# FFN operand forms split into two tile families, a reordered last gate/up chunk, and early loading of the first down-projection activations

A Trainium2 kernel in Tile, reviewed for correctness before it was run.

## The reference

~~~python
import math
import jax, jax.numpy as jnp
from jax import lax
import numpy as np
D_MODEL = 2048
BATCH = 1
SEQ = 512
DEPTH = 1
EPS = 1e-6
D_PLE = 256
RET_WIDTH = D_MODEL // 2
RET_HEAD_DIM = 128
RET_HEADS = RET_WIDTH // RET_HEAD_DIM
RET_CHUNK = 128
ROPE_BASE = 10000.0
SSD_WIDTH = D_MODEL - RET_WIDTH
SSD_HEAD_DIM = 64
SSD_HEADS = SSD_WIDTH // SSD_HEAD_DIM
SSD_GROUPS = 2
SSD_HEADS_PER_GROUP = SSD_HEADS // SSD_GROUPS
SSD_STATE = 128
SSD_CONV = 5
SSD_CHUNK = 128
SSD_CONV_DIM = SSD_WIDTH + 2 * SSD_GROUPS * SSD_STATE
D_MIX = RET_WIDTH + SSD_WIDTH
D_FF = (11 * D_MODEL) // 4
FFN_CONV = 3
OFF_Q = 0
OFF_K = OFF_Q + RET_WIDTH
OFF_V = OFF_K + RET_WIDTH
OFF_G = OFF_V + RET_WIDTH
OFF_Z = OFF_G + RET_WIDTH
OFF_XBC = OFF_Z + SSD_WIDTH
OFF_DT = OFF_XBC + SSD_CONV_DIM
N_IN = OFF_DT + 2 * SSD_HEADS
kernel_name = 'hybrid_retention_ssd_encoder_layer'
def rmsnorm(t, w):
    tf = t.astype(jnp.float32)
    y = tf * lax.rsqrt(jnp.mean(tf * tf, axis=-1, keepdims=True) + EPS)
    return (y * w.astype(jnp.float32)).astype(t.dtype)
def rotary(t, positions):
    half = t.shape[-1] // 2
    inv_freq = ROPE_BASE ** (-jnp.arange(half, dtype=jnp.float32) / half)
    ang = positions.astype(jnp.float32)[..., None] * inv_freq
    cos = jnp.cos(ang)[:, :, None, :].astype(t.dtype)
    sin = jnp.sin(ang)[:, :, None, :].astype(t.dtype)
    t1, t2 = t[..., :half], t[..., half:]
    return jnp.concatenate([t1 * cos - t2 * sin, t1 * sin + t2 * cos], axis=-1)
def depthwise_conv(t, w, b):
    pad = w.shape[0] // 2
    y = lax.conv_general_dilated(t, w[:, None, :].astype(t.dtype), window_strides=(1,),
                                 padding=[(pad, pad)], dimension_numbers=('NWC', 'WIO', 'NWC'),
                                 feature_group_count=t.shape[-1])
    return y + b.astype(t.dtype)
def bidir_retention(q, k, v):
    b, L, H, dk = q.shape
    dv = v.shape[-1]
    C = RET_CHUNK
    n = L // C
    dt = q.dtype
    hh = jnp.arange(H, dtype=jnp.float32)
    lf = jnp.log1p(-jnp.exp2(-5.0 - hh))
    lb = jnp.log1p(-jnp.exp2(-5.5 - hh))
    idx = jnp.arange(C, dtype=jnp.float32)
    dist = idx[:, None] - idx[None, :]
    adist = jnp.abs(dist)
    mask = jnp.where(dist >= 0, jnp.exp(lf[:, None, None] * adist),
                     jnp.exp(lb[:, None, None] * adist)).astype(dt)
    q = q.reshape(b, n, C, H, dk)
    k = k.reshape(b, n, C, H, dk)
    v = v.reshape(b, n, C, H, dv)
    s = jnp.einsum('bnihd,bnjhd->bnhij', q, k) * mask
    intra = jnp.einsum('bnhij,bnjhv->bnihv', s, v)
    k_f = jnp.exp(lf[None, :] * (C - 1.0 - idx)[:, None]).astype(dt)
    k_b = jnp.exp(lb[None, :] * idx[:, None]).astype(dt)
    q_f = jnp.exp(lf[None, :] * (idx + 1.0)[:, None]).astype(dt)
    q_b = jnp.exp(lb[None, :] * (C - idx)[:, None]).astype(dt)
    dec_f = jnp.exp(lf * C).astype(dt)[:, None, None]
    dec_b = jnp.exp(lb * C).astype(dt)[:, None, None]
    kv_f = jnp.einsum('bnjhd,jh,bnjhv->nbhdv', k, k_f, v)
    kv_b = jnp.einsum('bnjhd,jh,bnjhv->nbhdv', k, k_b, v)
    def step_f(r, kv):
        return r * dec_f + kv, r
    def step_b(r, kv):
        return r * dec_b + kv, r
    r0 = jnp.zeros((b, H, dk, dv), dt)
    _, r_f = lax.scan(step_f, r0, kv_f)
    _, r_b = lax.scan(step_b, r0, kv_b, reverse=True)
    inter = (jnp.einsum('bnihd,ih,nbhdv->bnihv', q, q_f, r_f)
             + jnp.einsum('bnihd,ih,nbhdv->bnihv', q, q_b, r_b))
    return (intra + inter).reshape(b, L, H, dv)
def retention_group(proj, positions, norm_w):
    b, L, _ = proj.shape
    shp = (b, L, RET_HEADS, RET_HEAD_DIM)
    q = rotary(proj[..., OFF_Q:OFF_K].reshape(shp), positions)
    k = rotary(proj[..., OFF_K:OFF_V].reshape(shp), positions) * (RET_HEAD_DIM ** -0.5)
    v = proj[..., OFF_V:OFF_G].reshape(shp)
    g = proj[..., OFF_G:OFF_Z]
    o = bidir_retention(q, k, v)
    o = rmsnorm(o, norm_w.reshape(RET_HEADS, RET_HEAD_DIM)).reshape(b, L, RET_WIDTH)
    return jax.nn.silu(g) * o
def ssd_scan(x, dt, a, bm, cm):
    b, L, G, E, P = x.shape
    N = bm.shape[-1]
    Q = SSD_CHUNK
    c = L // Q
    x = x.reshape(b, c, Q, G, E, P)
    dt = dt.reshape(b, c, Q, G, E)
    bm = bm.reshape(b, c, Q, G, N)
    cm = cm.reshape(b, c, Q, G, N)
    xdt = x * dt[..., None]
    a_cs = jnp.cumsum(jnp.moveaxis(dt.astype(jnp.float32) * a, 2, -1), axis=-1)
    seg = a_cs[..., :, None] - a_cs[..., None, :]
    tril = jnp.tril(jnp.ones((Q, Q), dtype=bool))
    lmat = jnp.exp(jnp.where(tril, seg, -jnp.inf)).astype(x.dtype)
    cb = jnp.einsum('bclgn,bcsgn->bcgls', cm, bm)
    y_diag = jnp.einsum('bcgls,bcgels,bcsgep->bclgep', cb, lmat, xdt)
    decay_states = jnp.exp(a_cs[..., -1:] - a_cs).astype(x.dtype)
    states = jnp.einsum('bcsgn,bcges,bcsgep->cbgepn', bm, decay_states, xdt)
    chunk_decay = jnp.moveaxis(jnp.exp(a_cs[..., -1]).astype(x.dtype), 1, 0)[..., None, None]
    def step(h, inp):
        st, dec = inp
        return h * dec + st, h
    _, h_in = lax.scan(step, jnp.zeros_like(states[0]), (states, chunk_decay))
    y_off = jnp.einsum('bclgn,cbgepn,bcgel->bclgep', cm, h_in, jnp.exp(a_cs).astype(x.dtype))
    return (y_diag + y_off).astype(x.dtype).reshape(b, L, G, E, P)
def ssd_group(proj, conv_w, conv_b, dt_bias, a_log, d_skip, norm_w):
    b, L, _ = proj.shape
    G, E, P, N = SSD_GROUPS, SSD_HEADS_PER_GROUP, SSD_HEAD_DIM, SSD_STATE
    z = proj[..., OFF_Z:OFF_XBC]
    xbc = jax.nn.silu(depthwise_conv(proj[..., OFF_XBC:OFF_DT], conv_w, conv_b))
    xs = xbc[..., :SSD_WIDTH].reshape(b, L, G, E, P)
    bm = xbc[..., SSD_WIDTH:SSD_WIDTH + G * N].reshape(b, L, G, N)
    cm = xbc[..., SSD_WIDTH + G * N:].reshape(b, L, G, N)
    dt_raw = proj[..., OFF_DT:N_IN]
    dt_f = jax.nn.softplus(dt_raw[..., :SSD_HEADS] + dt_bias[0]).reshape(b, L, G, E)
    dt_b = jax.nn.softplus(dt_raw[..., SSD_HEADS:] + dt_bias[1]).reshape(b, L, G, E)
    a_f = -jnp.exp(a_log[0].astype(jnp.float32)).reshape(G, E)
    a_b = -jnp.exp(a_log[1].astype(jnp.float32)).reshape(G, E)
    y_f = ssd_scan(xs, dt_f, a_f, bm, cm)
    y_b = jnp.flip(ssd_scan(jnp.flip(xs, 1), jnp.flip(dt_b, 1), a_b,
                            jnp.flip(bm, 1), jnp.flip(cm, 1)), 1)
    y_self = jnp.einsum('blgn,blgn->blg', cm, bm)[..., None, None] * dt_b[..., None] * xs
    y = y_f + y_b - y_self + d_skip.reshape(G, E)[..., None] * xs
    y = (y.reshape(b, L, SSD_WIDTH) * jax.nn.silu(z)).reshape(b, L, G, SSD_WIDTH // G)
    return rmsnorm(y, norm_w.reshape(G, SSD_WIDTH // G)).reshape(b, L, SSD_WIDTH)
def conv_glu_ffn(h, w_gate, w_up, conv_w, conv_b, w_down):
    gate = depthwise_conv(h @ w_gate, conv_w, conv_b)
    return (jax.nn.gelu(gate, approximate=True) * (h @ w_up)) @ w_down
def setup_inputs(seed: int = 0) -> dict:
    key = jax.random.key(seed)
    ks = iter(jax.random.split(key, 32))
    def nrm(shape, scale):
        return jax.random.normal(next(ks), shape, jnp.float32) * scale
    def gain(shape):
        return 1.0 + nrm(shape, 0.02)
    x = nrm((BATCH, SEQ, D_MODEL), 1.0)
    p = nrm((DEPTH, BATCH, SEQ, D_PLE), 1.0)
    positions = (jnp.arange(SEQ, dtype=jnp.int32)[None, :]
                 + jax.random.randint(next(ks), (BATCH, 1), 0, 1024, dtype=jnp.int32))
    u = jax.random.uniform(next(ks), (DEPTH, 2, SSD_HEADS), jnp.float32)
    dt0 = jnp.exp(u * (math.log(0.1) - math.log(0.001)) + math.log(0.001))
    ssd_dt_bias = dt0 + jnp.log(-jnp.expm1(-dt0))
    ssd_a_log = jnp.log(jax.random.uniform(next(ks), (DEPTH, 2, SSD_HEADS), jnp.float32, 1.0, 16.0))
    return {
        'x': x,
        'p': p,
        'positions': positions,
        'norm_mix_w': gain((DEPTH, D_MODEL)),
        'w_in': nrm((DEPTH, D_MODEL, N_IN), D_MODEL ** -0.5),
        'ret_norm_w': gain((DEPTH, RET_WIDTH)),
        'ssd_conv_w': nrm((DEPTH, SSD_CONV, SSD_CONV_DIM), SSD_CONV ** -0.5),
        'ssd_conv_b': nrm((DEPTH, SSD_CONV_DIM), 0.02),
        'ssd_dt_bias': ssd_dt_bias,
        'ssd_a_log': ssd_a_log,
        'ssd_d': 1.0 + nrm((DEPTH, SSD_HEADS), 0.1),
        'ssd_norm_w': gain((DEPTH, SSD_WIDTH)),
        'w_out': nrm((DEPTH, D_MIX, D_MODEL), D_MIX ** -0.5),
        'norm_ffn_w': gain((DEPTH, D_MODEL)),
        'ffn_w_gate': nrm((DEPTH, D_MODEL, D_FF), D_MODEL ** -0.5),
        'ffn_w_up': nrm((DEPTH, D_MODEL, D_FF), D_MODEL ** -0.5),
        'ffn_conv_w': nrm((DEPTH, FFN_CONV, D_FF), FFN_CONV ** -0.5),
        'ffn_conv_b': nrm((DEPTH, D_FF), 0.02),
        'ffn_w_down': nrm((DEPTH, D_FF, D_MODEL), D_FF ** -0.5),
        'ple_norm_w': gain((DEPTH, D_MODEL)),
        'ple_w_gate': nrm((DEPTH, D_MODEL, D_MODEL), D_MODEL ** -0.5),
        'ple_b_gate': nrm((DEPTH, D_MODEL), 0.02),
        'ple_w_proj': nrm((DEPTH, D_PLE, D_MODEL), D_PLE ** -0.5),
        'final_norm_w': gain((D_MODEL,)),
    }
def reference(x, p, positions, norm_mix_w, w_in, ret_norm_w, ssd_conv_w, ssd_conv_b,
              ssd_dt_bias, ssd_a_log, ssd_d, ssd_norm_w, w_out, norm_ffn_w, ffn_w_gate,
              ffn_w_up, ffn_conv_w, ffn_conv_b, ffn_w_down, ple_norm_w, ple_w_gate,
              ple_b_gate, ple_w_proj, final_norm_w):
    h = x
    for i in range(DEPTH):
        hn = rmsnorm(h, norm_mix_w[i])
        proj = hn @ w_in[i]
        ret = retention_group(proj, positions, ret_norm_w[i])
        ssd = ssd_group(proj, ssd_conv_w[i], ssd_conv_b[i], ssd_dt_bias[i], ssd_a_log[i],
                        ssd_d[i], ssd_norm_w[i])
        h = h + jnp.concatenate([ret, ssd], axis=-1) @ w_out[i]
        hn = rmsnorm(h, norm_ffn_w[i])
        h = h + conv_glu_ffn(hn, ffn_w_gate[i], ffn_w_up[i], ffn_conv_w[i], ffn_conv_b[i], ffn_w_down[i])
        gate = jax.nn.sigmoid(rmsnorm(h, ple_norm_w[i]) @ ple_w_gate[i] + ple_b_gate[i])
        h = h + gate * (p[i] @ ple_w_proj[i])
    return rmsnorm(h, final_norm_w)
_first_inputs = setup_inputs
def setup_inputs(seed=0):
    import zlib
    import numpy as np
    out = dict(_first_inputs(seed))
    spreads = {}
    factors = {'ret_norm_w': 8.0,
     'ssd_conv_b': 2.932,
     'ssd_norm_w': 5.133,
     'norm_ffn_w': 4.483,
     'ffn_conv_b': 6.714,
     'ple_norm_w': 8.0,
     'ple_b_gate': 8.0,
     'final_norm_w': 2.876}
    for name, (base, spread) in spreads.items():
        noise = np.random.default_rng([zlib.crc32(name.encode()), seed]).standard_normal(out[name].shape)
        drawn = base * np.exp(spread * noise) if base else spread * noise
        out[name] = __import__('jax').numpy.asarray(drawn.astype(out[name].dtype))
    for name, factor in factors.items():
        out[name] = (out[name] * factor).astype(out[name].dtype)
    return out
_drawn_inputs = setup_inputs
def setup_inputs(seed=0):
    import zlib
    import numpy as np
    out = dict(_drawn_inputs(seed))
    spreads = {}
    factors = {'ret_norm_w': 31.881,
     'ssd_norm_w': 30.226,
     'ple_norm_w': 200.0,
     'ple_b_gate': 200.0,
     'final_norm_w': 23.831,
     'norm_ffn_w': 2.832,
     'ffn_conv_b': 2.74,
     'p': 8.0,
     'ple_w_gate': 8.0,
     'ple_w_proj': 8.0}
    for name, (base, spread) in spreads.items():
        noise = np.random.default_rng([zlib.crc32(name.encode()), seed]).standard_normal(out[name].shape)
        drawn = base * np.exp(spread * noise) if base else spread * noise
        out[name] = __import__('jax').numpy.asarray(drawn.astype(out[name].dtype))
    for name, factor in factors.items():
        out[name] = (out[name] * factor).astype(out[name].dtype)
    return out
~~~

## The kernel before

This version passed the check below.

Parts that the change does not touch are left out, as marked.

~~~python
import math
from collections import deque
from contextlib import ExitStack
import numpy as np
import concourse.bass as bass
import concourse.tile as tile
from concourse import mybir
from concourse._compat import with_exitstack
F32 = mybir.dt.float32
F32R = mybir.dt.float32r
I32 = mybir.dt.int32
AF = mybir.ActivationFunctionType
ALU = mybir.AluOpType
AX = mybir.AxisListType
PSUM = bass.MemoryType.PSUM
DRAM = bass.MemoryType.DRAM
P = 128
T = 512
NB = T // P
D = 2048
KC = D // P
D_FF = 5632
FC = D_FF // P
D_PLE = 256
PC = D_PLE // P
HEADS = 8
GROUPS = 2
HPG = 8
HD = 64
SSD_HEADS = GROUPS * HPG
EPS = 1e-6
RW = 1024
OFF_Q, OFF_K, OFF_V, OFF_G, OFF_Z, OFF_XBC, OFF_DT = 0, 1024, 2048, 3072, 4096, 5120, 6656
CONV_CH = 12
_VEC = {}
_n = 0
for _name, _w in (("norm_mix", KC), ("ret_norm", 8), ("ssd_norm", 8), ("conv_w", 5 * CONV_CH),
                  ("conv_b", CONV_CH), ("norm_ffn", KC), ("fconv_w", 3 * FC), ("fconv_b", FC),
                  ("ple_norm", KC), ("ple_b", KC), ("final", KC)):
    _VEC[_name] = (_n, _w)
    _n += _w
N_VEC = _n
FORMS = range(7)
KP = KC // 2
EARLY = 4
DOWN = [(0, 1), (2, 3), (4, 5), (6, 7), (8, 9), (10,)]
XBC_ORDER = [8, 12, 10, 0, 1, 2, 3, 9, 11, 4, 5, 6, 7]
MASK_W = T + 3 * P
MAGIC = 1.5 * 2.0 ** 23
# ... lines 50 to 64 left out
def layer(ctx: ExitStack, tc: tile.TileContext, xT, pT, pos, w_xbc, w_v, w_z, w_q, w_k, w_g,
          vecs, dtb, alog, dskip, w_out, w_gate, w_up, w_down, w_ple, w_proj, consts, masks, outT):
    nc = tc.nc
    V, S, G, TE = nc.vector, nc.scalar, nc.gpsimd, nc.tensor
    const = ctx.enter_context(tc.tile_pool(name="const", bufs=1))
    smalls = ctx.enter_context(tc.tile_pool(name="smalls", bufs=1))
    wp = ctx.enter_context(tc.tile_pool(name="wp", bufs=3))
    opx = ExitStack()
    op = opx.enter_context(tc.tile_pool(name="op", bufs=1))
    mix = ExitStack()
    rope = mix.enter_context(tc.tile_pool(name="rope", bufs=1))
    mixr = mix.enter_context(tc.tile_pool(name="mixr", bufs=1, side="right"))
    ps = ctx.enter_context(tc.tile_pool(name="ps", bufs=4, space=PSUM))
    dram = ctx.enter_context(tc.tile_pool(name="dram", bufs=1, space=DRAM))
    def mm_bank():
        return ps.tile([P, T], F32, name="mm")
    def mx_bank():
        return ps.tile([P, T], F32, name="mx")
# ... lines 83 to 85 left out
    def tick():
        if queue:
            f = queue.popleft()
            if f is not None:
                f()
    def soon(stages):
# ... lines 92 to 115 left out
    OUT_ORDER = [n for j in range(KP) for n in (j, j + KP)]
    TAIL = OUT_ORDER[-6:]
    for n in OUT_ORDER[:-6]:
        add_chunk(w_out, n)
    for u in range(2):
        for n in TAIL:
            units.append(w_out[n, :, 1024 * u:1024 * (u + 1)])
    for c in range(FC):
        for k in FORMS:
            units.append((c, k))
    for ds in DOWN:
        for u in range(8):
            for d in ds:
                units.append(w_down[d, u])
    for n in range(KC):
# ... lines 131 to 135 left out
    AHEAD = 2
    FETCH = 4
    def parts(n):
        return [slice(1024 // n * j, 1024 // n * (j + 1)) for j in range(n)]
    gu_raw, gu_sum = {}, {}
    gu_pool = [None, None]
    NEEDS = {0: (0,), 1: (1,), 2: (2, 3)}
    def fetch_block(c, b):
        if c >= FC or (c, b) in gu_raw or (c % 2 and gu_pool[0] is None):
            return
        if c % 2:
            r = gu_pool[0].tile([P, 1024], F32, name="rawB", bufs=4)
        else:
            r = wp.tile([P, 1024], F32, name="raw", bufs=4)
        nc.sync.dma_start(r, (w_gate, w_up)[b // 2][c, :, 1024 * (b % 2):1024 * (b % 2 + 1)])
        gu_raw[c, b] = r
    def fetch(i, pieces=1):
        if i >= len(units):
            return
        if isinstance(units[i], tuple):
            for b in NEEDS.get(units[i][1], ()):
                fetch_block(units[i][0], b)
        elif i not in raws:
            r = wp.tile([P, 1024], F32, name="raw", bufs=4)
# ... lines 160 to 162 left out
    def weight_form(c, k):
# ... lines 164 to 171 left out
        if k == 2:
            V.tensor_tensor(w11, w11, w12, op=ALU.add)
            gu_sum[c] = f6 = gu_pool[1].tile([P, 1024], F32, name="wsum", bufs=1)
# ... lines 175 to 185 left out
    def split(i, pool=None, pieces=1):
        if i < len(units) and i not in splits:
            with tc.high_priority():
                if isinstance(units[i], tuple):
                    r = weight_form(*units[i])
                else:
                    fetch(i)
                    r = raws.pop(i)
                if pool:
                    hi = pool.tile([P, 1024], F32R, name=f"whi{i}")
                    lo = pool.tile([P, 1024], F32R, name=f"wlo{i}")
                else:
                    hi = wp.tile([P, 1024], F32R, name="whi", bufs=3)
                    lo = wp.tile([P, 1024], F32R, name="wlo", bufs=3)
                for sl in parts(pieces):
                    S.copy(hi[:, sl], r[:, sl])
                    V.tensor_tensor(lo[:, sl], r[:, sl], hi[:, sl].bitcast(F32), op=ALU.subtract)
                splits[i] = (hi, lo)
                if not pool:
                    ahead = FETCH
                    if i + FETCH < len(units) and isinstance(units[i + FETCH], tuple):
                        ahead = 2 * FETCH
                    for j in range(i + 1, i + ahead + 1):
# ... lines 209 to 219 left out
    vec = const.tile([P, N_VEC], F32, name="vec")
    cst = const.tile([P, 3 * P + 1], F32, name="cst")
    ident, up_tri, lo_tri = cst[:, 0:P], cst[:, P:2 * P], cst[:, 2 * P:3 * P]
    inv_col = cst[:, 3 * P:3 * P + 1]
    def vcol(name, i):
        return vec[:, _VEC[name][0] + i:_VEC[name][0] + i + 1]
    def vall(name):
        a, w = _VEC[name]
        return vec[:, a:a + w]
    ones_r = const.tile([P, P], F32R, name="ones_r")
    ones = ones_r.bitcast(F32)
    fill = const.tile([P, 16], F32, name="fill")
    mhalf = const.tile([P, 16], F32, name="mhalf")
    Rb = const.tile([P, T], F32, name="Rb")
    cosR = rope.tile([P, T], F32, name="cosR")
    sinR = rope.tile([P, T], F32, name="sinR")
    rcol = const.tile([P, NB], F32, name="rcol")
    rhalf = const.tile([P, NB], F32, name="rhalf")
    quad = {}
    def operands(c, src, wcol):
        if c % 4 == 0:
            quad[c // 4] = op.tile([P, 8 * T], F32R, name=f"X{c // 4}").rearrange("p (c n) -> p c n", n=T)
        hi, lo = quad[c // 4][:, 2 * (c % 4)], quad[c // 4][:, 2 * (c % 4) + 1]
        S.activation(hi, src, AF.Copy, scale=wcol)
        V.scalar_tensor_tensor(lo, src, wcol, hi.bitcast(F32), op0=ALU.mult, op1=ALU.subtract)
        return hi, lo
    def half_chunk(bank, xops, u):
        hi, lo = next_unit()
        h3 = hi.rearrange("p (k n) -> p k n", n=P)
        l3 = lo.rearrange("p (k n) -> p k n", n=P)
        for kk in range(8):
            k = u * 8 + kk
# ... lines 252 to 255 left out
    def gemm_chunk(xops):
# ... lines 257 to 259 left out
        return bank
    def ssq_mm(bank, sq, first, last):
        nb = sq.shape[-1] // P
        for b in range(nb):
            TE.matmul(bank[:, b:b + 1], sq[:, b * P:(b + 1) * P], ones[:, 0:1],
                      start=(first and b == 0), stop=(last and b == nb - 1))
    def rstd(dst, ssum, n):
        w = dst.shape[-1]
        t = smalls.tile([P, NB], F32, name="rstd_t", bufs=2)
        V.tensor_scalar(t[:, 0:w], ssum, 1.0 / n, EPS, op0=ALU.mult, op1=ALU.add)
        G.tensor_tensor(dst, t[:, 0:w], mhalf[:, 0:w], op=ALU.pow)
    def diag_tokens(r, pool):
        nb = r.shape[-1]
        rh = smalls.tile([P, NB], F32R, name="bc_rh", bufs=2)[:, 0:nb]
        rl = smalls.tile([P, NB], F32, name="bc_rl", bufs=2)[:, 0:nb]
        dh = pool.tile([P, NB, P], F32R, name="bc_dh")[:, 0:nb]
        dl = pool.tile([P, NB, P], F32R, name="bc_dl")[:, 0:nb]
        idb = ident.unsqueeze(1).broadcast_to([P, nb, P])
        V.tensor_copy(rh, r)
        V.tensor_tensor(dh, idb, rh.bitcast(F32).unsqueeze(2).broadcast_to([P, nb, P]), op=ALU.mult)
        V.tensor_tensor(rl, r, rh.bitcast(F32), op=ALU.subtract)
        V.tensor_tensor(dl, idb, rl.unsqueeze(2).broadcast_to([P, nb, P]), op=ALU.mult)
        return dh, dl
    def bcast_mm(dh, dl):
        w = dh.shape[1] * P
        bank = mx_bank()[:, 0:w]
        TE.matmul(bank, ones_r, dh.rearrange("p b n -> p (b n)"), start=True, stop=False)
        TE.matmul(bank, ones_r, dl.rearrange("p b n -> p (b n)"), start=False, stop=True)
        return bank
    def silu_of_half(dst, uh, th):
        S.activation(th, uh, AF.Tanh)
        V.scalar_tensor_tensor(dst, th, 1.0, uh, op0=ALU.add, op1=ALU.mult)
    class SumSq:
# ... lines 293 to 295 left out
        def add(self, src, on_pool=False):
            if self.acc is None:
                self.acc = sq = self.acc_pool.tile([P, src.shape[-1]], F32, name=self.name)
            else:
                sq = self.pool.tile([P, src.shape[-1]], F32, name="sqp" if on_pool else "sq",
                                    bufs=2 if on_pool else self.bufs)
            if on_pool:
                G.tensor_tensor(sq, src, src, op=ALU.mult)
            else:
                S.activation(sq, src, AF.Square)
            if sq is not self.acc:
                G.tensor_tensor(self.acc, self.acc, sq, op=ALU.add)
    def token_norm(ss, pool, then=None, into=None):
        box = []
        def one():
            bank = mx_bank()
            ssq_mm(bank, ss.acc, True, True)
            rstd(rcol, bank[:, 0:NB], D)
            if into is None:
                box.append(diag_tokens(rcol, pool))
            else:
                V.tensor_tensor(into, ident.unsqueeze(1).broadcast_to([P, NB, P]),
                                rcol.unsqueeze(2).broadcast_to([P, NB, P]), op=ALU.mult)
        def two():
            if into is None:
                bank = bcast_mm(*box[0])
            else:
                bank = mx_bank()
                TE.matmul(bank, ones, into.rearrange("p b n -> p (b n)"), start=True, stop=True)
            S.copy(Rb, bank)
            if then:
                then()
        return [one, two]
    xT_v = xT.rearrange("(c p) t -> c p t", p=P)
    A = mixr.tile([P, NB, 32], F32, name="A")
    nA = mixr.tile([P, NB, 32], F32, name="nA")
    dt_t = mixr.tile([P, NB, 32], F32, name="dt")
    ea = mixr.tile([P, NB, 32], F32, name="ea")
    wst = mixr.tile([P, NB, 32], F32, name="wst")
    dec = mixr.tile([P, NB, 32], F32, name="dec")
    dsk = mixr.tile([P, SSD_HEADS], F32, name="dsk")
    rows_d = dram.tile([32, T], F32, name="rows_d")
    dtb_t = mixr.tile([P, 32], F32, name="dtb")
    alog_t = mixr.tile([P, 32], F32, name="alog")
    with tc.tile_pool(name="start", bufs=1) as st:
        xs = []
        xr = []
        for q in range(8):
            t = st.tile([P, 2, T], F32, name=f"xr{q}")
            xr.append(t)
            xs += [t[:, 0], t[:, 1]]
        nm = mixr.tile([P, KC + 8], F32, name="nm")[:, 0:KC]
        nc.scalar.dma_start(nm, vecs[:, 0:KC])
        V.memset(ones, 1.0)
        V.memset(mhalf, -0.5)
        S.activation(rhalf, mhalf[:, 0:NB], AF.Copy, scale=1.0)
        with tc.high_priority(10000):
            nc.sync.dma_start(xs[0], xT_v[0])
            fetch(0, 2)
# ... lines 355 to 364 left out
        posi = st.tile([P, T], I32, name="posi")
# ... lines 366 to 368 left out
        for c in range(KC):
            xops.append(operands(c, xs[c], nm[:, c:c + 1]))
            if c % 2 == 0 and c < 8:
                split(c // 2, st, 2 if c == 0 else 1)
        for c in range(KC):
            ss.add(xs[c], on_pool=(c % 2 == 0))
# ... lines 375 to 384 left out
    per = mix.enter_context(tc.tile_pool(name="per", bufs=1, reuse_waits="tile"))
    v_t = per.tile([P, NB, RW], F32, name="v")
    y_t = [per.tile([P, NB, T], F32, name=f"y{i}") for i in range(GROUPS)]
    spare = per.tile([P, NB, T], F32, name="spare")
    ssd = ExitStack()
    sp = ssd.enter_context(tc.tile_pool(name="ssd", bufs=2, reuse_waits="tile"))
# ... lines 391 to 438 left out
    def conv_silu(bank, j, out):
        pre = sp.tile([P, T], F32, name="pre", bufs=4)
        acc = sp.tile([P, T], F32, name="cacc", bufs=2)
# ... lines 442 to 450 left out
    BT, CT = {}, {}
    def xbc(i, bank):
        j = XBC_ORDER[i]
        if j >= 8:
            t = sp.tile([P, T], F32, name="Bt" if j < 10 else "Ct", bufs=2)
# ... lines 456 to 458 left out
        xt = sp.tile([P, T], F32, name="xt", bufs=2)
# ... lines 460 to 470 left out
    def ssd_stages(g):
# ... lines 472 to 477 left out
        def prep():
# ... lines 479 to 481 left out
            box["Btok"] = Btok = sp.tile([P, T], F32, name="Btok", bufs=1)
# ... lines 483 to 487 left out
            box["CB"] = CB = sp.tile([P, T], F32, name="CB", bufs=1)
            S.copy(CB, cbp)
        def scaled(c, dr):
            xd = sp.tile([P, T], F32, name="xd", bufs=2)
            V.tensor_tensor(xd.rearrange("p (h n) -> p h n", n=HD), y3(c), heads(wst, c, g, dr), op=ALU.mult)
            box[("xd", dr)] = xd
        def state(c, dr):
# ... lines 495 to 497 left out
            h = spare[:, i] if i < NB else sp.tile([P, T], F32, name=f"h{i}", bufs=1)
# ... lines 499 to 507 left out
        def matrix(c):
            bcs = []
            for dr in range(2):
                bc = sp.tile([P, HPG, P], F32, name=f"bc{dr}", bufs=2 - dr)
# ... lines 512 to 527 left out
            M = bcs[0]
# ... lines 529 to 532 left out
        def output(c):
            M = box[("M", c)]
# ... lines 535 to 539 left out
            for dr in range(2):
                if (c, dr) in h_in:
                    offp = mx_bank()
                    TE.matmul(offp, Ct[:, c * P:(c + 1) * P], h_in[(c, dr)], start=True, stop=True)
                    offs.append((dr, offp))
            G.tensor_tensor(y3(c), y3(c),
                            dsk[:, HPG * g:HPG * (g + 1)].unsqueeze(2).broadcast_to([P, HPG, HD]), op=ALU.mult)
            V.tensor_tensor(y[:, c], y[:, c], yp, op=ALU.add)
            for dr, offp in offs:
                t = sp.tile([P, T], F32, name="xd", bufs=2)
# ... lines 550 to 571 left out
    def panel():
        banks = [mm_bank() for _ in range(NB)]
        for u in range(8):
            hi, lo = next_unit()
            for b in range(NB):
                sl = slice(b * P, (b + 1) * P)
                for kk in range(2):
                    k = 2 * u + kk
                    xh, xl = xops[k]
                    wh = hi[:, kk * T:(kk + 1) * T]
                    wl = lo[:, kk * T:(kk + 1) * T]
                    TE.matmul(banks[b], xh[:, sl], wh, start=(k == 0), stop=False)
                    TE.matmul(banks[b], xh[:, sl], wl, start=False, stop=False)
# ... lines 585 to 587 left out
    def v_panel(pn):
        banks = panel()
        with tc.high_priority():
            for b, bank in enumerate(banks):
                S.activation(v_t[:, b, pn * T:(pn + 1) * T], bank, AF.Copy, scale=rcol[:, b:b + 1])
    turns = []
    V.tensor_tensor(dtf, first[1][0:32, :], Rb[0:32, :], op=ALU.mult)
    xbc(0, first[0])
    xbc(2, first[2])
# ... lines 597 to 606 left out
    a1r = sp.tile([P, T], F32R, name="r_a1", bufs=1)
    a1 = a1r.bitcast(F32)
    a2, m, f, acc = (v_t[:, i, T:2 * T] for i in range(4))
    def wrap(dst, src, magic):
        V.tensor_scalar(m, src, magic, magic, op0=ALU.add, op1=ALU.subtract)
        V.tensor_tensor(dst, src, m, op=ALU.subtract)
    def rot_a():
        V.tensor_copy(a1r, sinR)
        V.tensor_tensor(a2, sinR, a1, op=ALU.subtract)
        V.tensor_scalar(acc, a1, INV2PI[0], None, op0=ALU.mult)
        wrap(acc, acc, MAGIC2)
# ... lines 618 to 628 left out
    def rot_d():
        V.tensor_scalar(f, acc, 0.25, None, op0=ALU.add)
        for src, dst in ((acc, sinR), (f, cosR)):
            wrap(src, src, MAGIC)
            V.tensor_scalar(src, src, 0.49999994, -0.49999994, op0=ALU.min, op1=ALU.max)
            S.activation(dst, src, AF.Sin, scale=2.0 * math.pi)
            G.tensor_tensor(dst, dst, Rb, op=ALU.mult)
    later(rot_a, rot_b(a2, 0), rot_b(a1, 1), rot_b(a2, 1), rot_b(a1, 2), rot_c, rot_d)
    sT = [spare, y_t[0]]
    def z_panel(g):
        y = y_t[g]
        banks = panel()
        rs = smalls.tile([P, NB], F32, name="r_x", bufs=2)
        sg = smalls.tile([P, NB], F32, name="ss", bufs=2)
        uhs = []
        for b in range(NB):
            uh = sp.tile([P, T], F32, name="pre", bufs=4)
            with tc.high_priority():
                S.activation(uh, banks[b], AF.Copy, scale=rhalf[:, b:b + 1])
            uhs.append(uh)
        def gate(b):
            def go():
                th = sp.tile([P, T], F32, name="cacc", bufs=2)
# ... lines 652 to 655 left out
                if b == NB - 1:
                    rstd(rs, sg, T)
                    for bb in range(NB):
                        S.activation(y[:, bb], y[:, bb], AF.Copy, scale=rs[:, bb:bb + 1])
            return go
        def turn(jj):
            def go():
                tp = mx_bank()
                for b in range(NB):
                    TE.transpose(tp[:, b * P:(b + 1) * P], y[:, b, jj * P:(jj + 1) * P], ident)
                S.copy(sT[g][:, jj], tp)
            return go
        def pair(f1, f2):
# ... lines 669 to 679 left out
    ssd.close()
    ret = ExitStack()
    rp = ret.enter_context(tc.tile_pool(name="ret", bufs=1, reuse_waits="tile"))
    o_t = [y_t[1][:, h] if h < NB else rp.tile([P, T], F32, name=f"o{h}") for h in range(HEADS)]
    def rotary(bank, nm):
        sw = rp.tile([P, T], F32, name="sw", bufs=2)
        a = rp.tile([P, T], F32, name="rot", bufs=2)
        with tc.high_priority():
            S.copy(sw[0:64], bank[64:128])
            S.copy(sw[64:128], bank[0:64])
            V.tensor_tensor(a, bank, cosR, op=ALU.mult)
        V.tensor_tensor(sw, sw, sinR, op=ALU.mult)
        V.tensor_tensor(a, a, sw, op=ALU.add)
        hi = rp.tile([P, T], F32R, name=nm + "h", bufs=1)
        lo = rp.tile([P, T], F32R, name=nm + "l", bufs=1)
        S.copy(hi, a)
        V.tensor_tensor(lo, a, hi.bitcast(F32), op=ALU.subtract)
        return hi, lo
    masked = {}
    def load_mask(h):
        masked[h] = rp.tile([P, 2 * T], F32, name="mask", bufs=1)[:, 0:MASK_W]
        nc.sync.dma_start(masked[h], masks[h])
    norms = []
    def head(h, q, k):
        box = {}
        pr = []
        vh = rp.tile([P, NB, P], F32R, name="vh", bufs=1)
        vl = rp.tile([P, NB, P], F32R, name="vl", bufs=1)
        vs = v_t[:, :, h * P:(h + 1) * P]
        def score(b):
            bank = mx_bank()
            sl = slice(b * P, (b + 1) * P)
            mm3(bank, k[0][:, sl], k[1][:, sl], q[0], q[1], True, True)
            pt = rp.tile([P, T], F32, name="pt", bufs=2)
            V.tensor_tensor(pt, bank, masked[h][:, 3 * P - b * P:3 * P - b * P + T], op=ALU.mult)
            ph = rp.tile([P, T], F32R, name="ph", bufs=2)
            pl_ = rp.tile([P, T], F32R, name="pl", bufs=2)
            S.copy(ph, pt)
            V.tensor_tensor(pl_, pt, ph.bitcast(F32), op=ALU.subtract)
            pr.append((ph, pl_))
        def out(b):
# ... lines 721 to 723 left out
        def one():
            score(0)
            S.copy(vh, vs)
            V.tensor_tensor(vl, vs, vh.bitcast(F32), op=ALU.subtract)
            score(1)
            while norms:
# ... lines 730 to 737 left out
        def three():
            out(2)
            out(3)
            S.copy(o_t[h], box["o"])
            box["sq"] = rp.tile([P, T], F32, name="sq", bufs=1)
            S.activation(box["sq"], o_t[h], AF.Square)
        def four():
            sb = mx_bank()
            ssq_mm(sb, box["sq"], True, True)
            r = smalls.tile([P, NB], F32, name="r_x", bufs=2)
            rstd(r, sb[:, 0:NB], P)
# ... lines 749 to 757 left out
    for h in range(HEADS):
        bank = gemm_chunk(xops)
        uh = rp.tile([P, T], F32, name="pt", bufs=2)
        th = rp.tile([P, T], F32, name="sw", bufs=2)
        with tc.high_priority():
            V.scalar_tensor_tensor(uh, bank, 0.5, Rb, op0=ALU.mult, op1=ALU.mult)
        silu_of_half(th, uh, th)
        V.tensor_tensor(o_t[h], o_t[h], th, op=ALU.mult)
    mops = []
    for j in range(8):
        mops.append(operands(j, sT[j // 4][:, j % 4], vcol("ssd_norm", j)))
    for j in range(8):
        mops.append(operands(8 + j, o_t[j], vcol("ret_norm", j)))
    ret.close()
    mix.close()
    edge = ctx.enter_context(tc.tile_pool(name="edge", bufs=1, side="right"))
    edge.tile([P, 504], F32, name="edge")
    h_d = dram.tile([KC, P, T], F32, name="h_d")
    acts_d = dram.tile([FC, P, T], F32, name="acts_d")
    HT = T // 2
    SLOT = (0, 1, 4, 3, 5, 6, 2)
    E = {}
    xw = {}
    def form_tiles(j):
        if j < EARLY:
            E[j] = tuple(fa_p.tile([P, 7, HT], F32R, name=f"E{x}{j}") for x in "hl")
        else:
            t = op.tile([P, 8 * T], F32R, name=f"X{j - EARLY}")
            E[j] = tuple(t[:, o:o + 7 * HT].rearrange("p (s n) -> p s n", n=HT) for o in (112, 112 + 7 * HT))
    def form_split(j, a, n, src):
        hi, lo = (e[:, a:a + n] for e in E[j])
        S.copy(hi, src)
        V.tensor_tensor(lo, src, hi.bitcast(F32), op=ALU.subtract)
    def blocks(j):
        return [xw[j][:, i] for i in range(4)]
    def singles(j):
        form_split(j, 0, 1, xw[j][:, 0:1])
        form_split(j, 1, 2, xw[j][:, 2:4])
    def sums(j, which):
        x11, x21, x12, x22 = blocks(j)
        if which == 0:
            t = late_p.tile([P, 2, HT], F32, name="es", bufs=2)
            V.tensor_tensor(t[:, 0], x21, x22, op=ALU.subtract)
            V.tensor_tensor(t[:, 1], t[:, 0], x11, op=ALU.subtract)
            form_split(j, 3, 2, t)
        else:
            V.tensor_tensor(x21, x11, x21, op=ALU.subtract)
            V.tensor_tensor(x12, x12, x22, op=ALU.subtract)
            V.tensor_tensor(x12, x12, x21, op=ALU.subtract)
            form_split(j, 5, 2, xw[j][:, 1:3])
    g1 = ExitStack()
    low = g1.enter_context(tc.tile_pool(name="low", bufs=1, side="right"))
    low.tile([P, 16], F32, name="low")
    fa_p = g1.enter_context(tc.tile_pool(name="fa", bufs=1, side="right", reuse_waits="tile"))
    gu_pool[1] = fa_p
    ssq_p = g1.enter_context(tc.tile_pool(name="ssqp", bufs=1, side="right", reuse_waits="tile"))
    late = ExitStack()
    late_p = late.enter_context(tc.tile_pool(name="late", bufs=1, side="right", reuse_waits="tile"))
    ss = SumSq(late_p, acc_pool=ssq_p)
    def out_done(i, n, bank):
        j = i // 2
        if i % 2 == 0:
            xw[j] = late_p.tile([P, 4, HT], F32, name="xw", bufs=4)
        hc = late_p.tile([P, T], F32, name="hc", bufs=3)
        nc.sync.dma_start(hc, xT_v[n])
        with tc.high_priority():
            V.tensor_tensor(hc, bank, hc, op=ALU.add)
        ss.add(hc)
        nc.gpsimd.dma_start(h_d[n], hc)
        S.activation(xw[j][:, 2 * (i % 2):2 * (i % 2) + 2], hc, AF.Copy, scale=vcol("norm_ffn", n))
    def forms(j):
        form_tiles(j)
        singles(j)
        sums(j, 0)
        sums(j, 1)
    for i, n in enumerate(OUT_ORDER[:-6]):
        out_done(i, n, gemm_chunk(mops))
        if i % 2 and i // 2 < EARLY:
            forms(i // 2)
    banks = [mm_bank() for _ in range(4)] + [mx_bank() for _ in range(2)]
    for bank in banks:
        half_chunk(bank, mops, 0)
    forms(EARLY)
    for i, n in enumerate(TAIL):
        half_chunk(banks[i], mops, 1)
        out_done(10 + i, n, banks[i])
        if i == 1:
            forms(EARLY + 1)
    rest = range(EARLY + 2, KP)
    for j in rest:
        form_tiles(j)
        singles(j)
    for j in rest:
        sums(j, 0)
    for j in rest:
        sums(j, 1)
    late.close()
    m1 = g1.enter_context(tc.tile_pool(name="m1", bufs=1, side="right", reuse_waits="tile"))
    gu_pool[0] = g1.enter_context(tc.tile_pool(name="w1", bufs=1, side="right", reuse_waits="tile"))
    norm_stages = token_norm(ss, None, into=m1.tile([P, NB, P], F32, name="acc", bufs=2))
    def prod(out, slot, start, stop):
        hi, lo = (w.rearrange("p (k n) -> p k n", n=P) for w in next_unit())
        for j in range(KP):
            eh, el = (e[:, slot] for e in E[j])
            mm3(out, hi[:, j], lo[:, j], eh, el, start and j == 0, stop and j == KP - 1, True)
        tick()
    def ffn_chunk(c):
        R, PQ = mm_bank(), mm_bank()
        r, p, q = R[:, 0:HT], PQ[:, 0:HT], PQ[:, HT:T]
        prod(r, SLOT[0], True, True)
        ab = m1.tile([P, T], F32, name="ab", bufs=2)
        cc = m1.tile([P, HT], F32, name="cc", bufs=1)
        s = m1.tile([P, 2, T], F32, name="s", bufs=2)
        gate, up = s[:, 0], s[:, 1]
        with tc.high_priority():
            S.copy(ab[:, 0:HT], r)
        prod(p, SLOT[1], True, True)
        if c == 0:
            norm_stages[0]()
        prod(r, SLOT[2], False, True)
        with tc.high_priority():
            S.activation(ab[:, HT:T], r, AF.Copy, scale=-1.0)
        prod(q, SLOT[3], True, True)
        with tc.high_priority():
            S.copy(cc, q)
        prod(r, SLOT[4], False, True)
        with tc.high_priority():
            V.tensor_tensor(up[:, HT:T], cc, r, op=ALU.subtract)
        prod(q, SLOT[5], False, True)
        with tc.high_priority():
            V.tensor_tensor(s[:, :, 0:HT], PQ.rearrange("p (n t) -> p n t", n=2),
                            ab.rearrange("p (n t) -> p n t", n=2), op=ALU.add)
        if c == 0:
            norm_stages[1]()
        V.tensor_tensor(up, up, Rb, op=ALU.mult)
        prod(r, SLOT[6], False, True)
        with tc.high_priority():
            S.copy(gate[:, HT:T], r)
        acc = m1.tile([P, T], F32, name="acc", bufs=2)
        V.tensor_tensor(gate, gate, Rb, op=ALU.mult)
        S.activation(acc, gate, AF.Identity, bias=vcol("fconv_b", c), scale=vcol("fconv_w", FC + c))
        V.scalar_tensor_tensor(acc[:, 1:T], gate[:, 0:T - 1], vcol("fconv_w", c), acc[:, 1:T],
                               op0=ALU.mult, op1=ALU.add)
        V.scalar_tensor_tensor(acc[:, 0:T - 1], gate[:, 1:T], vcol("fconv_w", 2 * FC + c), acc[:, 0:T - 1],
                               op0=ALU.mult, op1=ALU.add)
        S.activation(acc, acc, AF.Gelu_apprx_tanh)
        V.tensor_tensor(acc, up, acc, op=ALU.mult)
        nc.gpsimd.dma_start(acts_d[c], acc)
    for c in range(FC):
        ffn_chunk(c)
    g1.close()
    opx.close()
    main = ctx.enter_context(tc.tile_pool(name="main", bufs=1, reuse_waits="tile"))
    h_all = main.tile([P, KC, T], F32, name="h")
    h_t = [h_all[:, c] for c in range(KC)]
    acts = {}
    def load_act(c, pool):
        a = main.tile([P, T], F32, name="fup", bufs=3)
        nc.gpsimd.dma_start(a, acts_d[c])
        hi = pool.tile([P, T], F32R, name=f"ah{c % 8}")
        lo = pool.tile([P, T], F32R, name=f"al{c % 8}")
        S.copy(hi, a)
        V.tensor_tensor(lo, a, hi.bitcast(F32), op=ALU.subtract)
        acts[c] = (hi, lo)
    sides = {}
    def open_group(g):
        sides[g] = e = ExitStack()
        e.p = e.enter_context(tc.tile_pool(name=f"acts{g}", bufs=1, side="left" if g % 2 else "right",
                                           reuse_waits="tile"))
    def chunks(g):
        return [4 * d + k for d in DOWN[g] for k in range(4)]
    open_group(0)
    for c in chunks(0):
        load_act(c, sides[0].p)
    for n in range(KC):
        nc.gpsimd.dma_start(h_t[n], h_d[n])
    def down_group(g, ss):
        last = g + 1 == len(DOWN)
        if not last:
            open_group(g + 1)
            ahead = chunks(g + 1)
        for u in range(8):
            banks = [mm_bank(), mm_bank()]
            for i, d in enumerate(DOWN[g]):
                hi, lo = (w.rearrange("p (k n) -> p k n", n=2 * P) for w in next_unit())
                for nn, bank in enumerate(banks):
                    sl = slice(nn * P, (nn + 1) * P)
                    for k in range(4):
                        ah, al = acts[4 * d + k]
                        mm3(bank, hi[:, k, sl], lo[:, k, sl], ah, al, i == 0 and k == 0,
                            i + 1 == len(DOWN[g]) and k == 3)
            for nn, bank in enumerate(banks):
                n = 2 * u + nn
                with tc.high_priority():
                    V.tensor_tensor(h_t[n], h_t[n], bank, op=ALU.add)
                if ss:
                    ss.add(h_t[n])
            if not last and u < len(ahead):
                load_act(ahead[u], sides[g + 1].p)
            tick()
        if last:
            sides[g].close()
        else:
            sides[g].close()
    ss = SumSq(main)
    for g in range(len(DOWN)):
        if g + 1 == len(DOWN):
            op = ctx.enter_context(tc.tile_pool(name="op2", bufs=1, side="right", reuse_waits="tile"))
        down_group(g, ss if g + 1 == len(DOWN) else None)
    xops = [operands(c, h_t[c], vcol("ple_norm", c)) for c in range(KC)]
    later(*token_norm(ss, main))
    pops = []
    for c in range(PC):
        pr = main.tile([P, T], F32, name="pp", bufs=4)
        nc.sync.dma_start(pr, pT[c * P:(c + 1) * P, :])
        hi = main.tile([P, T], F32R, name="ph", bufs=PC)
        lo = main.tile([P, T], F32R, name="pl", bufs=PC)
        S.copy(hi, pr)
        V.tensor_tensor(lo, pr, hi.bitcast(F32), op=ALU.subtract)
        pops.append((hi, lo))
    outT_v = outT.rearrange("(c p) t -> p c t", p=P)
    def ple_out(n, bank, proj, cols, hs):
        w = cols.stop - cols.start
        t = main.tile([P, T], F32, name="fpre", bufs=2)[:, 0:w]
        hn = h_t[n][:, cols]
        V.tensor_tensor(t, bank, Rb[:, cols], op=ALU.mult)
        S.activation(t, t, AF.Tanh, bias=vcol("ple_b", n), scale=0.5)
        V.scalar_tensor_tensor(t, t, 1.0, proj[:, cols], op0=ALU.add, op1=ALU.mult)
        V.scalar_tensor_tensor(hn, t, 0.5, hn, op0=ALU.mult, op1=ALU.add)
        hs.add(hn)
        S.activation(hn, hn, AF.Copy, scale=vcol("final", n))
    ss = SumSq(main)
    for n in range(KC):
        if n % 4 == 0:
            pj = []
            hi, lo = next_unit()
            h4 = hi.rearrange("p (n k m) -> p n k m", n=4, k=PC)
            l4 = lo.rearrange("p (n k m) -> p n k m", n=4, k=PC)
            for i in range(4):
                pb = mx_bank()
                for k in range(PC):
                    mm3(pb, h4[:, i, k], l4[:, i, k], pops[k][0], pops[k][1], k == 0, k == PC - 1)
                pp = main.tile([P, T], F32, name="pp", bufs=4)
                S.copy(pp, pb)
                pj.append(pp)
        if n < KC - 1:
# ... lines 1004 to 1006 left out
    def half_norm(bank, cols):
        one = SumSq(main, "ssq_h")
        with tc.high_priority():
            ple_out(KC - 1, bank, pj[3], cols, one)
        yield
        sb = mx_bank()
        ssq_mm(sb, ss.acc[:, cols], True, False)
        ssq_mm(sb, one.acc, False, True)
        r = smalls.tile([P, NB], F32, name="r_x", bufs=2)[:, 0:2]
        dg = main.tile([P, 2, P], F32, name="ssq_h")
        with tc.high_priority():
            rstd(r, sb[:, 0:2], D)
            V.tensor_tensor(dg, ident.unsqueeze(1).broadcast_to([P, 2, P]),
                            r.unsqueeze(2).broadcast_to([P, 2, P]), op=ALU.mult)
        yield
        Rp = mx_bank()[:, 0:HT]
        TE.matmul(Rp, ones, dg.rearrange("p b n -> p (b n)"), start=True, stop=True)
        Rs = main.tile([P, HT], F32, name="facc", bufs=2)
        S.copy(Rs, Rp)
        for q in range(8):
            pair = h_all[:, 2 * q:2 * q + 2, cols]
            if q % 4 == 3:
                G.tensor_tensor(pair, pair, Rs.unsqueeze(1).broadcast_to([P, 2, HT]), op=ALU.mult)
            elif cols.start:
                V.tensor_tensor(pair, pair, Rp.unsqueeze(1).broadcast_to([P, 2, HT]), op=ALU.mult)
            else:
                for i in range(2):
                    V.tensor_tensor(pair[:, i], pair[:, i], Rp, op=ALU.mult)
            nc.sync.dma_start(outT_v[:, 2 * q:2 * q + 2, cols], pair)
        yield
    for hf in range(2):
        cols = slice(hf * HT, (hf + 1) * HT)
        bank = mm_bank()[:, 0:HT]
        for k in range(KC):
            hi, lo = (t.rearrange("p (k n) -> p k n", n=P)[:, k % 8] for t in ws[k // 8])
            mm3(bank, hi, lo, xops[k][0][:, cols], xops[k][1][:, cols], k == 0, k == KC - 1)
            if hf and k in (9, 15):
                next(stages)
# ... lines 1045 to 1069 left out
def _layout(a):
    w_in = np.asarray(a["w_in"])[0]
    cst, masks = _constants()
    vecs = np.concatenate([
        _cols(a["norm_mix_w"]), _cols(a["ret_norm_w"]), _cols(a["ssd_norm_w"]), _cols(a["ssd_conv_w"]),
        _cols(a["ssd_conv_b"]), _cols(a["norm_ffn_w"]), _cols(a["ffn_conv_w"]), _cols(a["ffn_conv_b"]),
        _cols(a["ple_norm_w"]), _cols(a["ple_b_gate"]), _cols(a["final_norm_w"])], axis=1)
    down = np.asarray(a["ffn_w_down"])[0].reshape(FC // 4, 4, P, 8, 2 * P).transpose(0, 3, 2, 1, 4)
    proj = np.asarray(a["ple_w_proj"])[0].reshape(PC, P, 4, 4, P).transpose(2, 1, 3, 0, 4)
    out = {
# ... lines 1080 to 1094 left out
        "w_up": _chunks(np.asarray(a["ffn_w_up"])[0]),
        "w_down": down.reshape(FC // 4, 8, P, 1024),
        "w_ple": _chunks(np.asarray(a["ple_w_gate"])[0]),
        "w_proj": proj.reshape(4, P, 1024),
# ... lines 1099 to 1104 left out
def kernel(**inputs):
# ... lines 1106 to 1109 left out
    for name, a in _layout(inputs).items():
        arrays[f"in_{name}"] = a
        args.append(nc.dram_tensor(f"in_{name}", a.shape, mybir.dt.from_np(a.dtype), kind="ExternalInput").ap())
    args.append(nc.dram_tensor("out_T", (D, T), F32, kind="ExternalOutput").ap())
    with tile.TileContext(nc) as tc:
        layer(tc, *args)
    r = run_bass_kernel_spmd(nc, [arrays], core_ids=[0])
    return np.ascontiguousarray(r.results[0]["out_T"].T).reshape(1, T, D)
~~~

## The change

The seven-product gate/up stage keeps its activation forms in two parts per K pair, "A" with five forms and "B" with two; for the first four pairs (`j < EARLY`) each part is a tile of its own. The last feature chunk runs its products in the order 0, 2, 3, 4, 5, 1, 6, so every "A" tile is finished two products before the end. `first_acts` then reloads activation chunks 0 to 7 into the freed `Ea{j}` slots, and the down projection can start without waiting for a fresh pool. Smaller moves put the norm broadcast and the operand splits where they delay the matmuls less.

~~~diff
--- before.py
+++ after.py
@@ -39,9 +39,10 @@
                   ("ple_norm", KC), ("ple_b", KC), ("final", KC)):
     _VEC[_name] = (_n, _w)
     _n += _w
 N_VEC = _n
-FORMS = range(7)
+FORMS = (0, 1, 2, 3, 4, 5, 6)
+LAST_FORMS = (0, 2, 3, 4, 5, 1, 6)
 KP = KC // 2
 EARLY = 4
 DOWN = [(0, 1), (2, 3), (4, 5), (6, 7), (8, 9), (10,)]
 XBC_ORDER = [8, 12, 10, 0, 1, 2, 3, 9, 11, 4, 5, 6, 7]
@@ -120,9 +121,9 @@
     for u in range(2):
         for n in TAIL:
             units.append(w_out[n, :, 1024 * u:1024 * (u + 1)])
     for c in range(FC):
-        for k in FORMS:
+        for k in LAST_FORMS if c + 1 == FC else FORMS:
             units.append((c, k))
     for ds in DOWN:
         for u in range(8):
             for d in ds:
@@ -774,43 +775,45 @@
     edge.tile([P, 504], F32, name="edge")
     h_d = dram.tile([KC, P, T], F32, name="h_d")
     acts_d = dram.tile([FC, P, T], F32, name="acts_d")
     HT = T // 2
-    SLOT = (0, 1, 4, 3, 5, 6, 2)
+    SLOT = ("A0", "B0", "A2", "A1", "A3", "A4", "B1")
     E = {}
     xw = {}
     def form_tiles(j):
         if j < EARLY:
-            E[j] = tuple(fa_p.tile([P, 7, HT], F32R, name=f"E{x}{j}") for x in "hl")
+            a, b = (fa_p.tile([P, 2 * n * HT], F32R, name=f"E{x}{j}") for x, n in (("a", 5), ("b", 2)))
         else:
             t = op.tile([P, 8 * T], F32R, name=f"X{j - EARLY}")
-            E[j] = tuple(t[:, o:o + 7 * HT].rearrange("p (s n) -> p s n", n=HT) for o in (112, 112 + 7 * HT))
-    def form_split(j, a, n, src):
-        hi, lo = (e[:, a:a + n] for e in E[j])
+            a, b = t[:, 112:112 + 10 * HT], t[:, 112 + 10 * HT:112 + 14 * HT]
+        E[j] = {"A": a.rearrange("p (h s n) -> p h s n", h=2, n=HT), "B": b.rearrange("p (h s n) -> p h s n", h=2, n=HT)}
+    def form_split(j, x, a, n, src):
+        hi, lo = (E[j][x][:, h, a:a + n] for h in range(2))
         S.copy(hi, src)
         V.tensor_tensor(lo, src, hi.bitcast(F32), op=ALU.subtract)
     def blocks(j):
         return [xw[j][:, i] for i in range(4)]
     def singles(j):
-        form_split(j, 0, 1, xw[j][:, 0:1])
-        form_split(j, 1, 2, xw[j][:, 2:4])
+        form_split(j, "A", 0, 1, xw[j][:, 0:1])
+        form_split(j, "B", 0, 2, xw[j][:, 2:4])
     def sums(j, which):
         x11, x21, x12, x22 = blocks(j)
         if which == 0:
             t = late_p.tile([P, 2, HT], F32, name="es", bufs=2)
             V.tensor_tensor(t[:, 0], x21, x22, op=ALU.subtract)
             V.tensor_tensor(t[:, 1], t[:, 0], x11, op=ALU.subtract)
-            form_split(j, 3, 2, t)
+            form_split(j, "A", 1, 2, t)
         else:
             V.tensor_tensor(x21, x11, x21, op=ALU.subtract)
             V.tensor_tensor(x12, x12, x22, op=ALU.subtract)
             V.tensor_tensor(x12, x12, x21, op=ALU.subtract)
-            form_split(j, 5, 2, xw[j][:, 1:3])
+            form_split(j, "A", 3, 2, xw[j][:, 1:3])
     g1 = ExitStack()
-    low = g1.enter_context(tc.tile_pool(name="low", bufs=1, side="right"))
+    low = ctx.enter_context(tc.tile_pool(name="low", bufs=1, side="right"))
     low.tile([P, 16], F32, name="low")
-    fa_p = g1.enter_context(tc.tile_pool(name="fa", bufs=1, side="right", reuse_waits="tile"))
-    gu_pool[1] = fa_p
+    fa = ExitStack()
+    fa_p = fa.enter_context(tc.tile_pool(name="fa", bufs=1, side="right", reuse_waits="tile"))
+    gu_pool[1] = g1.enter_context(tc.tile_pool(name="wsum", bufs=1, side="right", reuse_waits="tile"))
     ssq_p = g1.enter_context(tc.tile_pool(name="ssqp", bufs=1, side="right", reuse_waits="tile"))
     late = ExitStack()
     late_p = late.enter_context(tc.tile_pool(name="late", bufs=1, side="right", reuse_waits="tile"))
     ss = SumSq(late_p, acc_pool=ssq_p)
@@ -821,11 +824,11 @@
         hc = late_p.tile([P, T], F32, name="hc", bufs=3)
         nc.sync.dma_start(hc, xT_v[n])
         with tc.high_priority():
             V.tensor_tensor(hc, bank, hc, op=ALU.add)
+        S.activation(xw[j][:, 2 * (i % 2):2 * (i % 2) + 2], hc, AF.Copy, scale=vcol("norm_ffn", n))
         ss.add(hc)
         nc.gpsimd.dma_start(h_d[n], hc)
-        S.activation(xw[j][:, 2 * (i % 2):2 * (i % 2) + 2], hc, AF.Copy, scale=vcol("norm_ffn", n))
     def forms(j):
         form_tiles(j)
         singles(j)
         sums(j, 0)
@@ -845,9 +848,10 @@
             forms(EARLY + 1)
     rest = range(EARLY + 2, KP)
     for j in rest:
         form_tiles(j)
-        singles(j)
+        with tc.high_priority():
+            singles(j)
     for j in rest:
         sums(j, 0)
     for j in rest:
         sums(j, 1)
@@ -857,12 +861,28 @@
     norm_stages = token_norm(ss, None, into=m1.tile([P, NB, P], F32, name="acc", bufs=2))
     def prod(out, slot, start, stop):
         hi, lo = (w.rearrange("p (k n) -> p k n", n=P) for w in next_unit())
         for j in range(KP):
-            eh, el = (e[:, slot] for e in E[j])
+            eh, el = (E[j][slot[0]][:, h, int(slot[1])] for h in range(2))
             mm3(out, hi[:, j], lo[:, j], eh, el, start and j == 0, stop and j == KP - 1, True)
         tick()
+    acts = {}
+    def first_acts():
+        for j in range(EARLY):
+            if j == 0:
+                a = m1.tile([P, 2, T], F32, name="s", bufs=2)
+            else:
+                a = gu_pool[0].tile([P, 1024], F32, name="rawB", bufs=4).rearrange("p (c t) -> p c t", c=2)
+            t = fa_p.tile([P, 10 * HT], F32R, name=f"Ea{j}")[:, 16:16 + 4 * T]
+            t = t.rearrange("p (c h t) -> p c h t", c=2, h=2)
+            nc.gpsimd.dma_start(a, acts_d[2 * j:2 * j + 2].rearrange("c p t -> p c t"))
+            with tc.high_priority():
+                S.copy(t[:, :, 0], a)
+                V.tensor_tensor(t[:, :, 1], a, t[:, :, 0].bitcast(F32), op=ALU.subtract)
+            for i in range(2):
+                acts[2 * j + i] = (t[:, i, 0], t[:, i, 1])
     def ffn_chunk(c):
+        last = c + 1 == FC
         R, PQ = mm_bank(), mm_bank()
         r, p, q = R[:, 0:HT], PQ[:, 0:HT], PQ[:, HT:T]
         prod(r, SLOT[0], True, True)
         ab = m1.tile([P, T], F32, name="ab", bufs=2)
@@ -870,9 +890,10 @@
         s = m1.tile([P, 2, T], F32, name="s", bufs=2)
         gate, up = s[:, 0], s[:, 1]
         with tc.high_priority():
             S.copy(ab[:, 0:HT], r)
-        prod(p, SLOT[1], True, True)
+        if not last:
+            prod(p, SLOT[1], True, True)
         if c == 0:
             norm_stages[0]()
         prod(r, SLOT[2], False, True)
         with tc.high_priority():
@@ -883,17 +904,22 @@
         prod(r, SLOT[4], False, True)
         with tc.high_priority():
             V.tensor_tensor(up[:, HT:T], cc, r, op=ALU.subtract)
         prod(q, SLOT[5], False, True)
+        if last:
+            first_acts()
+            prod(p, SLOT[1], True, True)
         with tc.high_priority():
             V.tensor_tensor(s[:, :, 0:HT], PQ.rearrange("p (n t) -> p n t", n=2),
                             ab.rearrange("p (n t) -> p n t", n=2), op=ALU.add)
+        if c:
+            V.tensor_tensor(up, up, Rb, op=ALU.mult)
+        prod(r, SLOT[6], False, True)
+        with tc.high_priority():
+            S.copy(gate[:, HT:T], r)
         if c == 0:
             norm_stages[1]()
-        V.tensor_tensor(up, up, Rb, op=ALU.mult)
-        prod(r, SLOT[6], False, True)
-        with tc.high_priority():
-            S.copy(gate[:, HT:T], r)
+            V.tensor_tensor(up, up, Rb, op=ALU.mult)
         acc = m1.tile([P, T], F32, name="acc", bufs=2)
         V.tensor_tensor(gate, gate, Rb, op=ALU.mult)
         S.activation(acc, gate, AF.Identity, bias=vcol("fconv_b", c), scale=vcol("fconv_w", FC + c))
         V.scalar_tensor_tensor(acc[:, 1:T], gate[:, 0:T - 1], vcol("fconv_w", c), acc[:, 1:T],
@@ -909,27 +935,23 @@
     opx.close()
     main = ctx.enter_context(tc.tile_pool(name="main", bufs=1, reuse_waits="tile"))
     h_all = main.tile([P, KC, T], F32, name="h")
     h_t = [h_all[:, c] for c in range(KC)]
-    acts = {}
     def load_act(c, pool):
         a = main.tile([P, T], F32, name="fup", bufs=3)
         nc.gpsimd.dma_start(a, acts_d[c])
         hi = pool.tile([P, T], F32R, name=f"ah{c % 8}")
         lo = pool.tile([P, T], F32R, name=f"al{c % 8}")
         S.copy(hi, a)
         V.tensor_tensor(lo, a, hi.bitcast(F32), op=ALU.subtract)
         acts[c] = (hi, lo)
-    sides = {}
+    sides = {0: fa}
     def open_group(g):
         sides[g] = e = ExitStack()
         e.p = e.enter_context(tc.tile_pool(name=f"acts{g}", bufs=1, side="left" if g % 2 else "right",
                                            reuse_waits="tile"))
     def chunks(g):
         return [4 * d + k for d in DOWN[g] for k in range(4)]
-    open_group(0)
-    for c in chunks(0):
-        load_act(c, sides[0].p)
     for n in range(KC):
         nc.gpsimd.dma_start(h_t[n], h_d[n])
     def down_group(g, ss):
         last = g + 1 == len(DOWN)
~~~

## The check

The check is the build for the chip, then a run in the instruction-level simulator with its race detector on. The run must end, and the outputs must be finite and agree with the reference within bounds. The ways it can end:

A. it passes
B. a data race: two accesses to the same memory (SBUF, PSUM or DRAM) that nothing orders, a PSUM bank conflict among them
C. a semaphore race: a wait that different increments can meet, or an increment or clear that is not ordered with a wait and can change what the wait sees
D. deadlock or hang: instructions wait on each other for ever, whether the build finds the cycle, the simulator stops, or the run times out
E. NaN or inf turns up in an output or on the way
F. wrong values: finite, but they differ from the reference by more than the check allows
G. a read of memory that was never written or still holds another tile's data, or an access out of bounds
H. the build refuses the kernel: no space, an operand or instruction that the hardware rules do not allow, or a check of the builder such as low-precision accumulation
I. the chip stops the program with an error

## The review, before the run

**Form mapping.** Old slots 0..6 become A0, B0, B1, A1, A2, A3, A4. The old `SLOT` (0,1,4,3,5,6,2) therefore maps to A0, B0, A2, A1, A3, A4, B1, which is the new tuple. `form_split` writes A0, B0–B1, A1–A2 and A3–A4, so every form is written. In the `op` tiles, a covers 112..2672 and b covers 2672..3696, within 4096.

**Order of weights against products.** `LAST_FORMS` is (0,2,3,4,5,1,6). With `last` set, the `prod` calls run SLOT 0,2,3,4,5,1,6, so each weight meets its own operand.

`weight_form` is only partly shown. The outputs imply these weights: w11, w21, w11+w12+w22, w11+w12, w12+w22, w22, and the sum of all four. The visible in-place write `V.tensor_tensor(w11, w11, w12, op=ALU.add)` at k=2 touches block 0, whose form 0 is already split. Form 1 needs block 1 untouched through k=2..5. Keeping the running sum in `gu_sum` suggests that it is, though hidden lines could contradict this.

Block 1 is now requested at position 5 of the chunk but may be needed at position 1. Lookahead is 8 units, so the split two units before the chunk already fetches through position 6.

**PSUM.** p and q share bank PQ. The Trainium skill's PSUM page says a starting matmul clears the written bits of the whole bank but not the data. In the last chunk, q gets form 3 (start) and form 5 (accumulate) before p starts. q is complete by then, so only its bits are lost. The old order relied on the same rule the other way round.

**Reuse of `Ea{j}`.** It has one slot per tag and both tiles are [P, 2560]. The last readers of the old tile are the form-5 matmuls, traced before `first_acts()`. Forms 1 and 6 read only "B". The new payload 16..2064 fits and is fully written before it is read.

**Staging slots.** `s` has two buffers: chunk 43 holds one and the j=0 load takes chunk 42's. `rawB` has four: chunk 43 fetches blocks 0, 2, 3, 1, and the three new tiles take 0, 2, 3, whose last splits are forms 3, 4 and 5. Block 1 is newest and keeps its slot. No slot cycle appears.

**DRAM.** Rows 0–7 of `acts_d` were stored long before and are tracked accesses. The "c p t -> p c t" view matches [P,2,T]. Eight chunks equal `chunks(0)`.

**Pool stacks.** The right side is edge, low, fa, wsum, ssqp, m1, w1. `g1.close()` pops w1 to wsum; `sides[0].close()` pops fa before group 2 opens on the right. Moving `low` to `ctx` keeps that order legal.

**Norm.** For c=0, `up` is scaled after `norm_stages[1]()`; for later chunks Rb already exists. `into` and chunk 0's `acc` use the two `acc` buffers in order.

**Space, the least trusted place.** The forms total is unchanged at 57344 bytes, and wsum keeps its 4096. During the down projection, however, fa now lives beside acts1: 57344 + 32768 + main.

Visible `main` tags are h 32768, fup 6144, ssq 2048, bc_dh and bc_dl 4096, pp 8192, ph and pl 8192, fpre 4096, ssq_h 1024 and facc 2048. That is 68608, plus the `sq` buffers. With two of those, main is 72704.

Beyond the shared base, edge, low and fa, this phase needs 32768 + 72704 = 105472. The gate/up phase needs op 65536 + wsum 4096 + ssqp 2048 + m1 17408 + w1 16384 = 105472, the same figure. That phase's total is unchanged by the edit and fitted before, at about 211950 bytes of the roughly 208 KiB the skill's SBUF page leaves usable. A third `sq` buffer would overflow; the default in `SumSq` is not shown, and two is likely.

**Numerics.** The hi/lo splits and sums are the same; in the last chunk only the issue order changes.

Chances: A 72, B 2, C 1, D 4, E 1, F 7, G 2, H 10, I 1.

Forecast: A.

## The result

The version passed the check. It also gave the right result on a Trainium2 chip.

## Which parts matter

Each of these was run through the same check:

- the change without its part at lines 43 to 124 (from `FORMS = range(7)`) of the kernel before: gave wrong values ("output 0 (1, 512, 2048): relative error 5.173e-01 (under 2e-2 is asked for); farthest at (0, 460, 229): -126.32839965820312 for 157.28759765625")

## Why

**Weights against operands.** The last chunk's product order is written twice. `for k in LAST_FORMS if c + 1 == FC else FORMS:` orders the weight units. The `if not last:` and `if last:` branches in `ffn_chunk` order the operands.

`prod` takes whatever `next_unit()` returns and is passed an operand slot but no unit, so nothing in the visible code compares the two orders. Both run 0, 2, 3, 4, 5, 1, 6 at c = 43, so every weight meets its own slot.

The run with a part left out decides this place. Without that part the weights come as 0, 1, 2, 3, 4, 5, 6 while the slots still come as 0, 2, 3, 4, 5, 1, 6. By count, positions 1 to 5 pair wrongly: five of the seven products in one of 44 chunks. That run ended with finite values and a relative error of 5.173e-01 against 2e-2 allowed.

**Bank PQ.** `p` and `q` are halves of one bank. By the Trainium skill's PSUM page, a starting matmul clears the written bits of its whole bank over the quadrants it writes, and leaves the data.

In the last chunk `prod(q, SLOT[3], True, True)` and `prod(q, SLOT[5], False, True)` are both done before `prod(p, SLOT[1], True, True)` starts. Had `p` been put between them, the second `q` product would have overwritten the first (not run). The sum from `PQ` into `s` is traced after both.

**The `Ea{j}` slots.** Pool `fa_p` has one slot per tag. `first_acts()` is called after `SLOT[5]`, which is "A4" and the last reader of an "A" tile. The two products left use "B0" and "B1". Tile therefore makes the new first write wait for matmuls that precede it in code.

With B0 and B1 still inside one seven-form tile, the copies would have to wait for the final product. Each new payload ends at element 16 + 2048 = 2064 of 2560, and one copy and one subtraction fill it.

**Staging.** Chunk 43's `s` is first written at `up[:, HT:T]`, before `first_acts()`, so the j = 0 load takes the other buffer. The three `rawB` loads follow the fetches of blocks 0, 2, 3 and 1 and reuse slots of those four tiles. The hidden lines of `weight_form` leave the last readers of those blocks partly unseen.

**Pools.** `low` now belongs to `ctx`, `wsum` has its own pool in `g1`, and `fa` is its own stack closed through `sides = {0: fa}`. Left inside `g1`, `low` would have been closed beneath a live `fa` (not run). The build succeeded, so the longer life of `fa` beside `main` and `acts1` fits.

**First chunk.** `Rb` is rewritten by `norm_stages[1]()`, now after `SLOT[6]`. The guard `if c:` keeps chunk 0 from scaling `up` by the previous norm's `Rb`. Without the guard the values would be finite and wrong (not run).

Only the unit order was tested by removal. The other places rest on the code and on the pass.

## On a chip

The version also gave the right result on a Trainium2 chip, so the shared `PQ` bank and the reused slots came out right there as well as in the simulator. The skill's PSUM page says that clearing another group's written bits gives wrong numbers and no error, so only such a comparison would show a slip there. How the early load changes the run time is shown by nothing here.

## The review in hindsight

The forecast was right. The deciding step was setting `LAST_FORMS` beside the traced `prod` calls and concluding that "each weight meets its own operand". The run without the unit order confirms that this pairing carries the result.

The PSUM step was sound too: it saw that `q` is complete before `p` starts, so clearing the bits costs nothing. The space count, named as least trusted, came out equal to the figure for the gate/up phase under a guess of two `sq` buffers. The successful build shows that the layout fits, but not the guess itself.

One real weakness is that the review did not say that nothing in `prod` ties a weight unit to a slot. That makes the pairing a place where a slip stays silent until values are compared.

## What to carry to other kernels

When a change permutes a loop whose weights come from a prefetch queue, write the order of the queue and the order of the consumer side by side, position by position. In this kernel a mismatch in one chunk of 44 built, ran to the end and gave finite wrong values. When two accumulation groups share a PSUM bank, check after any reordering that one is complete before the other's starting matmul, because that start clears the bits of the whole bank in the quadrants it writes.
